# A change to a kernel

A Trainium2 kernel in raw Bass. Each change is traced through the code before it is run; then its result is given, and at the end why.

## The inputs

From the reference program:

~~~python
D_MODEL = 1024
BATCH = 1
SEQ = 128
DEPTH = 2
DEC_BATCH = 1
DEC_SEQ = 256
PAST_LEN = 128
GRID_W = 64
N_HEADS = 8
N_KV_HEADS = 2
HEAD_DIM = 64
GQA_GROUP = N_HEADS // N_KV_HEADS
AXIS_ROPE_DIM = HEAD_DIM // 2
ROPE_THETA = 10000.0
Q_BLOCK = 128
ATT_Q = N_HEADS * HEAD_DIM
ATT_KV = N_KV_HEADS * HEAD_DIM
CONV_CH = 512
CONV_K = 31
FOURIER_GROUPS = 4
FOURIER_GROUP_CH = 128
FOURIER_CH = FOURIER_GROUPS * FOURIER_GROUP_CH
SGU_GROUPS = 4
SGU_GROUP_CH = 128
SGU_CH = SGU_GROUPS * SGU_GROUP_CH
CHUNK = 128
FFN_DIM = 2816
N_SUBLAYERS = 3
N_MOD = 3 * N_SUBLAYERS
EVEN_IN = ATT_Q + 2 * ATT_KV + 2 * CONV_CH
EVEN_OUT = ATT_Q + CONV_CH
ODD_IN = FOURIER_CH + 2 * SGU_CH
ODD_OUT = FOURIER_CH + SGU_CH
N_EVEN = (DEPTH + 1) // 2
N_ODD = DEPTH // 2
RMS_EPS = 1e-6
LN_EPS = 1e-5
kernel_name = 'hybrid_diffusion_prefix_trunk_step'
_drawn_inputs = setup_inputs
def setup_inputs(seed: int = 0) -> dict:
    key = jax.random.key(seed)
    ks = jax.random.split(key, 25)
    def nrm(k, shape, s):
        return jax.random.normal(k, shape, jnp.float32) * s
    return {
        'x_prompt': nrm(ks[0], (BATCH, SEQ, D_MODEL), 1.0),
        'x_sample': nrm(ks[1], (DEC_BATCH, DEC_SEQ, D_MODEL), 1.0),
        'cache_k': nrm(ks[2], (DEC_BATCH, N_EVEN, PAST_LEN, N_KV_HEADS, HEAD_DIM), 1.0),
        'cache_v': nrm(ks[3], (DEC_BATCH, N_EVEN, PAST_LEN, N_KV_HEADS, HEAD_DIM), 1.0),
        'c': nrm(ks[4], (DEC_BATCH, D_MODEL), 1.0),
        'c_ctx': nrm(ks[5], (D_MODEL,), 1.0),
        'w_mod': nrm(ks[6], (DEPTH, D_MODEL, N_MOD * D_MODEL), 0.3 * D_MODEL ** -0.5),
        'b_mod': nrm(ks[7], (DEPTH, N_MOD * D_MODEL), 0.01),
        'norm_g': 1.0 + nrm(ks[8], (DEPTH, N_SUBLAYERS, D_MODEL), 0.05),
        'ffn_w_in': nrm(ks[9], (DEPTH, 2, D_MODEL, 2 * FFN_DIM), D_MODEL ** -0.5),
        'ffn_w_out': nrm(ks[10], (DEPTH, 2, FFN_DIM, D_MODEL), FFN_DIM ** -0.5),
        'ev_w_in': nrm(ks[11], (N_EVEN, D_MODEL, EVEN_IN), D_MODEL ** -0.5),
        'ev_w_out': nrm(ks[12], (N_EVEN, EVEN_OUT, D_MODEL), EVEN_OUT ** -0.5),
        'q_norm_g': 1.0 + nrm(ks[13], (N_EVEN, HEAD_DIM), 0.05),
        'k_norm_g': 1.0 + nrm(ks[14], (N_EVEN, HEAD_DIM), 0.05),
        'conv_w': nrm(ks[15], (N_EVEN, CONV_K, CONV_CH), CONV_K ** -0.5),
        'conv_b': nrm(ks[16], (N_EVEN, CONV_CH), 0.01),
        'conv_norm_g': 1.0 + nrm(ks[17], (N_EVEN, CONV_CH), 0.05),
        'conv_norm_b': nrm(ks[18], (N_EVEN, CONV_CH), 0.01),
        'od_w_in': nrm(ks[19], (N_ODD, D_MODEL, ODD_IN), D_MODEL ** -0.5),
        'od_w_out': nrm(ks[20], (N_ODD, ODD_OUT, D_MODEL), ODD_OUT ** -0.5),
        'sgu_norm_g': 1.0 + nrm(ks[21], (N_ODD, SGU_CH), 0.05),
        'sgu_norm_b': nrm(ks[22], (N_ODD, SGU_CH), 0.01),
        'sgu_w': nrm(ks[23], (N_ODD, SGU_GROUPS, CHUNK, CHUNK), CHUNK ** -0.5),
        'sgu_b': 1.0 + nrm(ks[24], (N_ODD, SGU_GROUPS, CHUNK), 0.01),
    }
def setup_inputs(seed=0):
    import zlib
    import numpy as np
    out = dict(_drawn_inputs(seed))
    spreads = {}
    factors = {'cache_k': 8.0,
     'cache_v': 8.0,
     'b_mod': 3.836,
     'q_norm_g': 8.0,
     'conv_b': 8.0,
     'conv_norm_g': 8.0,
     'conv_norm_b': 8.0,
     'sgu_norm_g': 8.0,
     'sgu_norm_b': 8.0,
     'sgu_b': 8.0}
    for name, (base, spread) in spreads.items():
        noise = np.random.default_rng([zlib.crc32(name.encode()), seed]).standard_normal(out[name].shape)
        drawn = base * np.exp(spread * noise) if base else spread * noise
        out[name] = __import__('jax').numpy.asarray(drawn.astype(out[name].dtype))
    for name, factor in factors.items():
        out[name] = (out[name] * factor).astype(out[name].dtype)
    return out
~~~

## The kernel

This version passes the check below. Parts that the changes do not touch are left out, as marked.

~~~python
from contextlib import ExitStack
import numpy as np
import concourse.bass as bass
import concourse.mybir as mybir
FP32 = mybir.dt.float32
F32R = mybir.dt.float32r
ALU = mybir.AluOpType
ACT = mybir.ActivationFunctionType
AX = mybir.AxisListType
P = 128
D_MODEL, CTX, LAT, PAST = 1024, 128, 256, 128
TOK = CTX + LAT
TT = TOK // P
SEGS = [(0, 0, CTX), (1, CTX, TOK)]
# ... lines 15 to 17 left out
HEADS, KV_HEADS, HD = 8, 2, 64
QT = HEADS * HD // P
GRID_W, THETA = 64, 10000.0
CONV_CH, CONV_K = 512, 31
CT = CONV_CH // P
# ... lines 23 to 37 left out
RING = 4
MRING = 5
TRING = 6
STEP_TILES = [1, 2, 1, 2]
UNIT = 2048
# ... lines 43 to 65 left out
XT_N = TOK + 16
STAGE_BYTES = 2 * FT * TOK * 4
A_BMOD, A_NORM_G, A_ROWS = 0, MODT, MODT + N_SUB * KT
B_BMOD, B_CONV_B = 0, MODT
B_CN_G, B_CN_B, B_SN_G, B_SN_B = (B_CONV_B + CT * i for i in range(1, 5))
# ... lines 71 to 77 stand in the diff
    t = np.arange(LAT)
    row, col = (t // GRID_W).astype(np.float32), (t % GRID_W).astype(np.float32)
    half = HD // 2
    freq = (1.0 / np.float32(THETA) ** (np.arange(0, half, 2, dtype=np.float32) / np.float32(half))).astype(np.float32)
    ang = np.concatenate([row[:, None] * freq, col[:, None] * freq], axis=-1)
    cos = np.repeat(np.cos(ang), 2, axis=1).T
    sin = np.repeat(np.sin(ang), 2, axis=1).T * np.tile([-1.0, 1.0], half)[:, None]
    rope = np.concatenate([swap, np.tile(cos, (2, 1)), np.tile(sin, (2, 1))], axis=1)
# ... lines 86 to 95 stand in the diff
    def column_tiles(u, w, tiles):
        for h, t in enumerate(tiles):
            units[u, :, h] = w[:, t * P:(t + 1) * P].reshape(KT, P, P).transpose(1, 0, 2).reshape(P, HALF)
    def out_block(u, w, kt0, d0):
        for h in range(2):
            block = w[(kt0 + 2 * h) * P:(kt0 + 2 * h + 2) * P, d0 * P:(d0 + 4) * P]
            units[u, :, h] = block.reshape(2, P, 4 * P).transpose(1, 0, 2).reshape(P, HALF)
    for s in (0, 2, 3, 5):
# ... lines 104 to 106 left out
        for t in range(FFN_OUT_UNITS):
            rows = ffn_w_out[layer, which, 2 * t * P:(2 * t + 2) * P]
            units[UNIT0[s] + FT + t] = rows.reshape(2, P, HALF).transpose(1, 0, 2)
    a0 = HEADS * HD // P + 2 * KV_HEADS * HD // P
    tiles = [(a0, a0 + CT), (4, 5), (0, 1), (2, 3), (a0 + 1, a0 + CT + 1), (a0 + 2, a0 + CT + 2), (a0 + 3, a0 + CT + 3)]
    for j, pair in enumerate(tiles):
# ... lines 113 to 122 stand in the diff
    return units.reshape(UNITS, P, UNIT)
def modulation_pairs(w_mod):
    w = w_mod[0, :, 0:2 * D_MODEL].reshape(KT, P, 2, KT, P).transpose(3, 1, 0, 2, 4)
    return np.ascontiguousarray(w, dtype=np.float32).reshape(KT, P, UNIT)
def columns(*vectors):
    return np.ascontiguousarray(np.concatenate([np.asarray(v, np.float32).reshape(-1, P) for v in vectors]).T)
def modulation_rows(w_mod):
    w = w_mod.transpose(0, 2, 1).reshape(2 * MODT, P, D_MODEL)[FIRST_TILES:]
    return np.ascontiguousarray(w, dtype=np.float32)
def build(nc, cache_k, cache_v, c, c_ctx, sgu_w, sgu_b, k_ident, k_rope, k_fourier, w_units, w_pairs, w_rows,
          x_cols, cond_cols, cols_a, cols_b, conv_cols, sgu_rows, conv_quads, y_cols, new_cache_k, new_cache_v):
    ctx = ExitStack()
    with ctx:
        def sb(name, shape, dt=FP32, stack=ctx):
            return stack.enter_context(nc.sbuf_tensor(name, shape, dt))
        def sem(name):
            return ctx.enter_context(nc.semaphore(name))
# ... lines 140 to 142 left out
        w_lo = sb("w_lo", [P, RING, UNIT], F32R)
        w_hi = sb("w_hi", [P, RING, UNIT], F32R)
        m_raw = sb("m_raw", [P, MRING, UNIT])
        x = sb("x", [P, KT, TOK])
        a_hi = sb("a_hi", [P, KT, TOK], F32R)
        a_lo = sb("a_lo", [P, KT, TOK], F32R)
# ... lines 149 to 172 left out
        pick_half = sb("pick_half", [P, 2], stack=r)
        rot = sb("rot", [P, QT + 1, LAT], stack=r)
        kdup = sb("kdup", [P, KV_HEADS, TOK + PAST], stack=r)
        ck_nat = sb("ck_nat", [P, P], stack=r)
        v_nat = sb("v_nat", [P, TT + 1, P], stack=r)
        k_nat = sb("k_nat", [P, P], stack=r)
        q = ExitStack()
        qk_wide = sb("qk_wide", [P, 2 * TT, HD], stack=q)
        q.close()
        prob = sb("prob", [P, 2, TOK], stack=r)
        prob_t = sb("prob_t", [P, 2, TOK], stack=r)
        smax = sb("smax", [P, HEADS * TT], stack=r)
        smaxn = sb("smaxn", [P, HEADS * TT], stack=r)
        ssum = sb("ssum", [P, HEADS * TT], stack=r)
        srec = sb("srec", [P, HEADS * TT], stack=r)
        r.close()
# ... lines 189 to 199 stand in the diff
        bs = sb("bs", [P, CT, P], stack=r)
        r.close()
        sb("stage_room", [P, STAGE_BYTES // 4])
        ident = sb("ident", [P, P])
        ones = sb("ones", [P, P])
# ... lines 205 to 219 left out
        stat = sb("stat", [P, 32])
# ... lines 221 to 223 left out
        n_rms = sb("n_rms", [P, TOK])
        ps = ctx.enter_context(nc.psum_tensor("ps", [P, 8, 512], FP32))
        raw_in = [sem(f"raw_in{i}") for i in range(RING)]
        hi_done = sem("hi_done")
        lo_done = sem("lo_done")
        unit_done = sem("unit_done")
# ... lines 230 to 250 left out
        dve_self = sem("dve_self")
        acc_done = sem("acc_done")
        xt_hi_done, xt_ready, rms_copied, raw_scaled = (sem(n) for n in ("xt_hi_done", "xt_ready", "rms_copied", "raw_scaled"))
# ... lines 254 to 266 left out
        mix_hi, mix_ready = sem("mix_hi"), sem("mix_ready")
        quad_in = [sem(f"quad_in{i}") for i in range(CT - DVE_TILES)]
        quad_ready, quad_used, quad_out, half_scaled = (
            sem(n) for n in ("quad_ready", "quad_used", "quad_out", "half_scaled"))
        ln_mean_done, ln_xc, ln_sq, ln_stat, ln_ms, ln_root, ln_diag, ln_bc, ln_y = (
            sem(n) for n in ("ln_mean_done", "ln_xc", "ln_sq", "ln_stat", "ln_ms", "ln_root",
                             "ln_diag", "ln_bc", "ln_y"))
# ... lines 274 to 282 stand in the diff
        def probs(m):
            return e_sig if m % 2 else prob
        def conv_sum():
            return padded[:, 0, 0:CONV_N]
        def mod_rows(b):
# ... lines 288 to 291 left out
            return mod_rows(TRING + 2)
        def swapped():
            return m_raw[:, 1, 0:(QT + 1) * LAT].rearrange("p (j t) -> p j t", t=LAT)
        def quad_x(i):
# ... lines 296 to 301 stand in the diff
        def _(sp):
            def load_unit(u, i=0):
                sp.wait_ge(unit_done, u + 1 + RING * i)
                sp.dma_start(w_raw[:, slot(u), :].unsqueeze(1),
                             w_units[bass.ds(u + i * RING, 1)].rearrange("u p n -> p u n")).then_inc(raw_in[slot(u)], 16)
# ... lines 307 to 313 left out
            def load_ffn(s):
                u0, n = UNIT0[s], TILE0[s]
                if s == 0:
# ... lines 317 to 324 left out
                    for dst, src in ((vec_b[:], cols_b), (conv_wt[:], conv_cols), (quad_wt[:], conv_quads)):
                        sp.dma_start(dst, src).then_inc(vectors_in, 16)
                    sp.wait_ge(mod_used, MRING)
                    for cnd, src in enumerate((c_ctx.unsqueeze(0), c)):
                        sp.dma_start(cond_row(cnd), src.to_broadcast([P, D_MODEL])).then_inc(rows_in, 16)
# ... lines 330 to 336 left out
                done = 0
# ... lines 338 to 362 left out
            sp.wait_ge(unit_done, RING + UNIT0[1])
            def swap(lo, hi, done):
                for o in range(2):
                    sp.dma_start(swapped()[o:P:2, lo:hi, :], qk[1 - o:P:2, lo:hi, CTX:]).then_inc(done, 16)
            for dst, src in ((rope[:], k_rope), (ck_nat[:], cache_k[0, 0].rearrange("t g d -> t (g d)")),
                             (v_nat[:, TT, :], cache_v[0, 0].rearrange("t g d -> t (g d)"))):
                sp.dma_start(dst, src).then_inc(e_in, 16)
            for n in range(5, M0_UNITS):
# ... lines 371 to 374 left out
                if n == 7:
                    sp.wait_ge(qk_copied, QT + 2)
# ... lines 377 to 408 left out
        def _(pool):
# ... lines 410 to 450 left out
        def _(act):
# ... lines 452 to 457 left out
            def split(u, i=0):
                act.wait_ge(raw_in[slot(u)], 16 * (u // RING + 1) + 16 * i)
                act.wait_ge(unit_done, u + 1 + RING * i)
                nc.scalar.activation(w_hi[:, slot(u), :], w_raw[:, slot(u), :], ACT.Copy).then_inc(hi_done, 1)
            def preload(n, func):
                nc.scalar.activation(warm[:, n:n + 1], ones[:, 0:1], func)
            def norm_stats(n):
# ... lines 465 to 476 left out
                nc.scalar.activation(stat[:, 4:4 + TT], ps[:, 0, 0:TT], ACT.Sqrt, scale=1.0 / D_MODEL,
                                     bias=eps[:]).then_inc(root_done, 1)
            def norm(n, d0=0, d1=KT):
                for d in range(d0, d1):
                    for cnd, lo, hi in SEGS:
                        act.wait_ge(full_done, 2 * (KT * n + d) + cnd + 1)
                        nc.scalar.activation(a_hi[:, d, lo:hi], n_full[:, d, lo:hi], ACT.Identity,
                                             bias=m_shift[:, n, d, cnd:cnd + 1]).then_inc(a_hi_done, 1)
            def raw_norm(n, u0):
# ... lines 486 to 488 left out
                def high(d):
                    act.wait_ge(x_ready, KT * n + d + 1)
                    for cnd, lo, hi in SEGS:
                        ins = nc.scalar.activation(xt_hi[:, d, lo:hi], x[:, d, lo:hi], ACT.Copy,
                                                   scale=m_scale[:, n, d, cnd:cnd + 1])
# ... lines 494 to 501 left out
                nc.scalar.activation(stat[:, 4:4 + TT], ps[:, SUM_BANK_RAW, 0:TT], ACT.Sqrt, scale=1.0 / D_MODEL,
                                     bias=eps[:]).then_inc(root_done, 1)
# ... lines 504 to 509 left out
            def ffn(s):
                u0, f = UNIT0[s], FFN_AT[s]
                def raw_step(t):
                    act.wait_ge(raw_scaled, RAW_AT[s] + t + 1)
                    act.wait_ge(h_ready, FT * f + t + 1)
                    for cnd, lo, hi in SEGS:
                        at = V_COLS + 4 * t + cnd
# ... lines 517 to 565 left out
            def quad_evict(i):
                j = QUAD_TILES[i]
                act.wait_ge(quad_used, QUADS * (i + 1))
                nc.scalar.activation(conv[:, j, :], ps[:, 1, 0:CONV_N], ACT.Identity,
                                     bias=vec_b[:, B_CONV_B + j:B_CONV_B + j + 1]).then_inc(quad_out, 1)
            def qkv_evict(n):
                act.wait_ge(unit_done, RING + u + n + 1)
                for h in range(2):
# ... lines 574 to 576 left out
                    src = ps[:, QKV_BANK[n] + h, 0:TOK]
# ... lines 578 to 602 left out
            nc.scalar.activation(stat_row[:, 0:30], stat[:, 0:30], ACT.Sqrt).then_inc(qk_root, 1)
# ... lines 604 to 608 left out
            for g in range(KV_HEADS):
                for o in range(2):
                    nc.scalar.activation(kdup[o * HD:(o + 1) * HD, g, 0:TOK], qk[g * HD:(g + 1) * HD, QT, :],
                                         ACT.Copy, scale=HD ** -0.5).then_inc(kdup_done, 1)
            act.wait_ge(e_t, 2)
            nc.scalar.activation(k_nat[:], ps[:, 3, 0:P], ACT.Copy).then_inc(e_tc, 1)
# ... lines 615 to 619 left out
            def mix_high(j):
                act.wait_ge(pv_done, TT * (j + 1))
                nc.scalar.activation(a_hi[:, j, :], ps[:, 0, 0:TOK], ACT.Copy).then_inc(mix_hi, 1)
            def width(m):
                return CTX if m % TT == 0 else LAT + PAST
            def flipped_copy(m):
                if m:
                    act.wait_ge(pv_done, m)
                for h in range(2):
                    act.wait_ge(pt_done, 2 * m + h + 1)
                    nc.scalar.activation(prob_t[:, h, 0:width(m)], ps[:, 6 + h, 0:width(m)], ACT.Copy).then_inc(pt_copied, 1)
            for m in range(PAIR_STEPS):
# ... lines 632 to 636 left out
                for h in range(2):
                    n = 2 * m + h
                    ins = nc.scalar.activation(probs(m)[:, h, 0:width(m)], ps[:, SCORE_BANK[m % 2] + h, 0:width(m)], ACT.Exp,
                                               bias=smaxn[:, n:n + 1], scale=stat_row[:, n:n + 1], accum_out=ssum[:, n:n + 1])
# ... lines 641 to 646 left out
                nc.scalar.activation(probs(m)[:, 0, 0:width(m)], probs(m)[:, 0, 0:width(m)], ACT.Copy,
                                     scale=srec[:, 2 * m:2 * m + 1]).then_inc(prob_done, 1)
# ... lines 649 to 655 left out
            def layer_norm_root(m, src):
# ... lines 657 to 661 left out
                nc.scalar.activation(stat_row[:, 0:TT], stat[:, 0:TT], ACT.Sqrt).then_inc(ln_root, 1)
            layer_norm_root(0, qk)
            preload(8, ACT.Silu)
            for j in range(CT):
                act.wait_ge(ln_y, j + 1)
                nc.scalar.activation(qk[:, j, :], qk_sq[:, j, :], ACT.Silu, bias=vec_b[:, B_CN_B + j:B_CN_B + j + 1],
                                     scale=vec_b[:, B_CN_G + j:B_CN_G + j + 1]).then_inc(ln_out, 1)
                act.wait_ge(ln_out, j + 1)
                nc.scalar.activation(a_hi[:, QT + j, :], qk[:, j, :], ACT.Copy).then_inc(mix_hi, 1)
# ... lines 671 to 676 left out
            raw_norm(3, UNIT0[3])
            ffn(3)
            u = UNIT0[4]
            raw_norm(4, u)
            for j in range(CT):
# ... lines 682 to 693 stand in the diff
                act.wait_ge(ln_xc, CT + tt + 1)
                nc.scalar.activation(o_vn[:, tt, :], o_v[:, tt, :], ACT.Square,
# ... lines 696 to 724 stand in the diff
            raw_norm(5, UNIT0[5])
            ffn(5)
        @block.vector
        def _(dve):
            self_n = [0]
            def mark(ins):
                ins.then_inc(dve_self, 1)
                self_n[0] += 1
                return self_n[0]
            def split(u, i=0):
                dve.wait_ge(hi_done, u + 1 + RING * i)
                nc.vector.tensor_tensor(w_lo[:, slot(u), :], w_raw[:, slot(u), :], w_hi[:, slot(u), :].bitcast(FP32),
                                        ALU.subtract).then_inc(lo_done, 1)
# ... lines 738 to 742 left out
            def first_modulation(k):
                dve.wait_ge(cols_done, k + 1)
                nc.vector.tensor_scalar(m_shift[:, 0, k, :], ps[:, 7, 0:2], vec_a[:, A_BMOD + k:A_BMOD + k + 1], None, ALU.add)
                nc.vector.tensor_scalar(m_scale[:, 0, k, :], ps[:, 7, 2:4], scale_bias[:, k:k + 1],
                                        vec_a[:, A_NORM_G + k:A_NORM_G + k + 1], ALU.add, ALU.mult).then_inc(first_mods, 1)
            def mod_tile(n, i=0):
# ... lines 749 to 752 left out
                for cnd, out, done in ((0, row_products(), half_used), (1, mod_rows(n % TRING), tile_used)):
                    nc.vector.scalar_tensor_tensor(
                        out, mod_rows(n % TRING), 1.0, cond_row(cnd), ALU.mult, ALU.mult,
                        accum_out=mod_cols[:, bass.ds(FIRST_TILES + n + step * i, 1), cnd]).then_inc(done, 1)
            def mod_ready(tiles):
                dve.wait_ge(tile_used, TRING + tiles - FIRST_TILES)
            def bias(s, which):
                layer, m = s // 3, 3 * (s % 3) + which
                v, base = (vec_a, A_BMOD) if layer == 0 else (vec_b, B_BMOD)
# ... lines 762 to 765 left out
            def modulation_in(s):
                mod_ready((3 * s + 2) * KT)
                mark(nc.vector.tensor_tensor(m_shift[:, s], raw_mod(s, 0), bias(s, 0), ALU.add))
                dve.wait_ge(dve_self, mark(nc.vector.tensor_tensor(m_scale[:, s], raw_mod(s, 1), bias(s, 1), ALU.add)))
                g = vec_a[:, A_NORM_G + s * KT:A_NORM_G + (s + 1) * KT].unsqueeze(2).to_broadcast([P, KT, 2])
                dve.wait_ge(dve_self, mark(nc.vector.scalar_tensor_tensor(
                    m_scale[:, s], m_scale[:, s], 1.0, g, ALU.add, ALU.mult)))
            def modulation_gate(s):
                mod_ready(3 * (s + 1) * KT)
                n = mark(nc.vector.tensor_tensor(m_gate[:, s], raw_mod(s, 2), bias(s, 2), ALU.add))
                dve.wait_ge(dve_self, n)
                if s % 3 != 1:
                    dve.wait_ge(dve_self, mark(nc.vector.tensor_scalar(m_gate[:, s], m_gate[:, s], 0.5, None, ALU.mult)))
# ... lines 779 to 785 left out
            def inverse_rms(n):
                dve.wait_ge(root_done, n + 1)
                nc.vector.reciprocal(stat[:, 8:8 + TT], stat[:, 4:4 + TT]).then_inc(rms_done, 1)
            def scaled(n, d):
                for cnd, lo, hi in SEGS:
# ... lines 791 to 795 left out
                    nc.vector.scalar_tensor_tensor(n_full[:, d, lo:hi], root,
                                                   m_scale[:, n, d, cnd:cnd + 1], x[:, d, lo:hi],
                                                   ALU.mult, ALU.mult).then_inc(full_done, 1)
# ... lines 799 to 843 left out
            def ffn(s):
                u0, f, n = UNIT0[s], FFN_AT[s], TILE0[s]
                def raw_steps():
# ... lines 847 to 852 left out
                    for t in range(2):
                        dve.wait_ge(dve_self, ups[t])
                        dve.wait_ge(silu_done, FT * f + t + 1)
                        for cnd, lo, hi in SEGS:
                            at = V_COLS + 4 * t + 2 + cnd
# ... lines 858 to 882 left out
                done = 0
                for rounds, with_tiles in ROUNDS[s]:
                    with dve.Fori(0, rounds) as i:
                        for b in range(RING):
                            at = n + sum(STEP_TILES[:b])
# ... lines 888 to 1028 left out
            def attention(m):
                width = CTX if m % TT == 0 else LAT + PAST
                bank = SCORE_BANK[m % 2]
                dve.wait_ge(score_done, m + 1)
                at = slice(2 * m, 2 * m + 2)
                dve.wait_ge(dve_self, mark(nc.vector.tensor_reduce(smax[:, at], ps[:, bank:bank + 2, 0:width], axis=AX.X,
                                                                   op=ALU.max)))
                nc.vector.scalar_tensor_tensor(smaxn[:, at], smax[:, at], -1.0, stat_row[:, at], ALU.mult,
                                               ALU.mult).then_inc(max_done, 1)
# ... lines 1038 to 1040 left out
            def scale_second(m):
                width = CTX if m % TT == 0 else LAT + PAST
                dve.wait_ge(rec_done, m + 1)
                nc.vector.tensor_scalar(probs(m)[:, 1, 0:width], probs(m)[:, 1, 0:width], srec[:, 2 * m + 1:2 * m + 2], None,
                                        ALU.mult).then_inc(half_scaled, 1)
            def mix_low(j, src):
                dve.wait_ge(mix_hi, j + 1)
                nc.vector.tensor_tensor(a_lo[:, j, :], src, a_hi[:, j, :].bitcast(FP32), ALU.subtract).then_inc(mix_ready, 1)
# ... lines 1049 to 1055 left out
            for m in range(PAIR_STEPS):
# ... lines 1057 to 1064 left out
                if m == PAIR_STEPS - 2:
                    dve.wait_ge(conv_done, DVE_TILES)
                    a = mark(nc.vector.tensor_tensor(conv_sum(), conv[:, 0, :], conv[:, 2, :], ALU.add))
                    dve.wait_ge(dve_self, a)
                    dve.wait_ge(quad_out, 1)
                    a = mark(nc.vector.tensor_tensor(conv_sum(), conv_sum(), conv[:, 1, :], ALU.add))
            dve.wait_ge(dve_self, a)
            dve.wait_ge(quad_out, 2)
            nc.vector.tensor_tensor(conv_sum(), conv_sum(), conv[:, 3, :], ALU.add).then_inc(conv_summed, 1)
# ... lines 1074 to 1081 left out
            def layer_norm_scale(m, sums, diag):
                dve.wait_ge(ln_stat, m + 1)
                nc.vector.tensor_scalar(stat[:, 0:TT], sums, 1.0 / CONV_CH, LN_EPS, ALU.mult, ALU.add).then_inc(ln_ms, 1)
                dve.wait_ge(ln_root, m + 1)
                dve.wait_ge(dve_self, mark(nc.vector.reciprocal(stat[:, 8:8 + TT], stat_row[:, 0:TT])))
# ... lines 1087 to 1094 left out
            for j in range(CT):
                nc.vector.tensor_tensor(qk_sq[:, j, :].rearrange("p (a b) -> p a b", a=TT),
                                        qk[:, j, :].rearrange("p (a b) -> p a b", a=TT),
                                        ps[:, 1:1 + TT, TOK:], ALU.mult).then_inc(ln_y, 1)
            for j in range(CT):
                mix_low(QT + j, qk[:, j, :])
# ... lines 1101 to 1104 left out
            def mixed(d):
                if d % 4 < 3:
                    dve.wait_ge(y_done, (KT - 1) + (d // 4) * 3 + d % 4 + 1)
                else:
                    dve.wait_ge(unit_done, RING + UNIT0[1] + 10 + d // 4)
                residual(1, d)
            raw_boundary(2, mixed)
            ffn(2)
            ffn(3)
# ... lines 1114 to 1120 stand in the diff
            for tt in range(TT):
                nc.vector.tensor_scalar(o_v[:, tt, :], o_v[:, tt, :], stat[:, 4 + tt:5 + tt], None, ALU.add).then_inc(ln_xc, 1)
            split(u + 5)
            dve.wait_ge(ln_sq, CT + TT)
            nc.vector.tensor_scalar(stat[:, 8:8 + TT], stat[:, 8:8 + TT], 1.0 / CONV_CH, LN_EPS, ALU.mult, ALU.add
# ... lines 1126 to 1128 left out
            dve.wait_ge(dve_self, mark(nc.vector.reciprocal(stat[:, 12:12 + TT], stat_row[:, 0:TT])))
            for tt in range(TT):
                a = mark(nc.vector.scalar_tensor_tensor(o_vn[:, tt, :], o_v[:, tt, :], stat[:, 12 + tt:13 + tt], o_g[:, 0, :],
                                                        ALU.mult, ALU.mult))
                dve.wait_ge(dve_self, a)
# ... lines 1134 to 1142 stand in the diff
                                                 ps[:, SGU_BANK[g], 0:TOK].rearrange("p (a b) -> p a b", a=TT),
                                                 bs[:, g:g + 1, :].to_broadcast([P, TT, P]), ALU.add))
                dve.wait_ge(dve_self, a)
                nc.vector.tensor_tensor(o_sq[:, g, :], o_sq[:, g, :], o_u[:, g, :], ALU.mult).then_inc(o_bias, 1)
            for g in range(CT):
# ... lines 1148 to 1159 stand in the diff
            split(u + 11)
            modulation_in(5)
            def mixed_again(d):
                if d % 4 < 3:
                    dve.wait_ge(y_done, 3 * (KT - 1) + 6 + (d // 4) * 3 + d % 4 + 1)
                else:
                    dve.wait_ge(unit_done, RING + u + 9 + d // 4)
# ... lines 1167 to 1170 left out
        def _(pe):
            mm = nc.tensor.matmul
            def three(out, whi, wlo, mhi, mlo, start, stop):
                mm(out, whi, mhi, start=start, stop=False)
                mm(out, whi, mlo, start=False, stop=False)
# ... lines 1176 to 1178 left out
            def in_unit(u, banks, i=0, within={}, n=None):
                pe.wait_ge(lo_done, RING + u + 1 + RING * i)
                for k in range(KT):
                    if n:
                        pe.wait_ge(a_ready, KT * n + k + 1)
                    if k in within:
                        within[k]()
                    for h in range(2):
                        ins = three(ps[:, banks + h, 0:TOK], tile_of(w_hi, u, h * KT + k), tile_of(w_lo, u, h * KT + k),
                                    a_hi[:, k, :], a_lo[:, k, :], k == 0, k == KT - 1)
                ins.then_inc(unit_done, 1)
            def first_unit(u, banks, n):
                for k in range(KT):
                    pe.wait_ge(a_ready, KT * n + k + 1)
                    if k == 0:
                        pe.wait_ge(lo_done, RING + u + 1)
# ... lines 1195 to 1197 left out
                ins.then_inc(unit_done, 1)
            def raw_units(u, n):
                for m in range(2):
                    pe.wait_ge(lo_done, RING + u + m + 1)
                pe.wait_ge(x_ready, KT * n + 4)
                for k in range(KT):
                    pe.wait_ge(xt_ready, KT * (n - 2) + k + 1)
                    for m in range(2):
# ... lines 1206 to 1208 left out
                        if k == KT - 1:
                            ins.then_inc(unit_done, 1)
# ... lines 1211 to 1306 left out
            def proj_out(u, kt0, d0, last, ready, order=range(4), beside={}):
                pe.wait_ge(lo_done, RING + u + 1)
                for n, d in enumerate(order):
                    for k in range(4):
                        if n == 0:
                            pe.wait_ge(mix_ready, ready + k + 1)
                        at = k * 4 + d
                        ins = three(ps[:, d0 + d, 0:TOK], tile_of(w_hi, u, at), tile_of(w_lo, u, at),
                                    a_hi[:, kt0 + k, :], a_lo[:, kt0 + k, :], not last and k == 0, last and k == 3)
                    if last:
                        ins.then_inc(y_done if d < 3 else unit_done, 1)
                    if n in beside:
                        beside[n]()
                if not last:
                    ins.then_inc(unit_done, 1)
            def proj_out_by_row(u, kt0, d0, ready):
                pe.wait_ge(lo_done, RING + u + 1)
                for k in range(4):
                    pe.wait_ge(mix_ready, ready + k + 1)
                    for d in range(4):
                        at = k * 4 + d
# ... lines 1328 to 1448 left out
            def values(m):
# ... lines 1450 to 1452 left out
                if tt == 0 and j >= 1:
                    pe.wait_ge(mix_ready, j)
# ... lines 1455 to 1476 left out
            def variances(m, sq, bank):
                pe.wait_ge(ln_added, (CT - 1) * (m + 1))
                token_sums(ps[:, bank, :], sq[:, 0, :], 0, True).then_inc(ln_stat, 1)
# ... lines 1480 to 1488 left out
            def spread_beside():
                pe.wait_ge(ln_diag, 1)
                for tt in range(TT):
                    ins = mm(ps[:, 1 + tt, TOK:], ones[:], e_diag[:, tt, :], start=False, stop=False, skip_group_check=True)
                ins.then_inc(ln_bc, 1)
            proj_out(u + 7, 0, 0, False, 0, (2, 3, 1, 0), {0: means_beside})
            pe.wait_ge(ln_xc, CT)
            proj_out(u + 8, 0, 4, False, 0, (1, 2, 3, 0), {0: variances_beside, 1: spread_beside})
            pe.wait_ge(ln_y, CT)
            proj_out_by_row(u + 9, 4, 0, QT)
            proj_out(u + 10, 4, 4, True, QT)
            ffn(2)
            ffn(3)
# ... lines 1502 to 1565 stand in the diff
            proj_out(u + 9, 0, 4, True, 3 * QT)
# ... lines 1567 to 1577 stand in the diff
ADDED = KT - 2
SUMMED = [0, ADDED - 1] + [ADDED - 1 + (KT - 1) * n for n in range(1, 5)]
SUM_BANK_RAW, BC_BANK_RAW = 6, 7
RAW_AT = {2: 0, 3: 2, 4: 4, 5: 8}
V_COLS = 16
BUSY_OPENING = 22
IDLE_BANK, BUSY_SUMS, BUSY_SPREAD = 1, 2, 6
SCORE_BANK = [4, 2]
PAIR_STEPS = QT * TT
# ... lines 1587 to 1628 left out
~~~

## The check

Each version is built for the chip and then run in the instruction-level simulator with its race detector on. The run must end, and the outputs must be finite and agree with the reference within bounds. A version can fail by a data race, a semaphore race, a deadlock, NaN or inf, wrong values, a read of memory that it has not written, or a refusal by the build. The simulator fills memory that was never written with NaN and refuses most reads of bytes that still belong to an earlier tile.

## Change 1, to the kernel above

~~~diff
--- before.py
+++ after.py
@@ -71,7 +71,8 @@
 B_QG = B_CONV_B + 5 * CT
 B_KG, B_ROWS = B_QG + 1, B_QG + 2
 R_SWAP, R_COS, R_SIN, R_N = 0, P, P + LAT, P + 2 * LAT
-F_CH, F_LAT, F_CTX, F_N = 0, 2 * P, 2 * P + 4 * LAT, 2 * P + 4 * LAT + 2 * P
+F_CH, F_LAT, F_CTX, F_N = 0, 2 * P, 2 * P + 2 * LAT, 2 * P + 2 * LAT + CTX
+EVEN = {LAT: LAT // 2 + 1, CTX: CTX // 2 + 1}
 def shape_constants():
     ident = np.eye(P, dtype=np.float32)
     swap = ident.reshape(P // 2, 2, P)[:, ::-1].reshape(P, P)
@@ -86,10 +87,12 @@
     def dft(n):
         a = 2 * np.pi * (np.outer(np.arange(n), np.arange(n)) % n) / n
         return np.cos(a), np.sin(a)
+    def half_dft(n):
+        c, s = dft(n)
+        return np.concatenate([c[:, :n // 2 + 1], s[:, 1:n // 2]], axis=1)
     cc, cs = dft(P)
-    lc, ls = dft(LAT)
-    lat = np.concatenate([lc[0:P], -ls[0:P], lc[P:], -ls[P:]], axis=1)
-    fourier = np.concatenate([cc, cs, lat, cc, -cs], axis=1)
+    lat = half_dft(LAT)
+    fourier = np.concatenate([cc, -cs, lat[0:P], lat[P:], half_dft(CTX)], axis=1)
     return (ident, np.ascontiguousarray(rope, dtype=np.float32), np.ascontiguousarray(fourier, dtype=np.float32))
 def weight_units(ffn_w_in, ffn_w_out, ev_w_in, ev_w_out, od_w_in, od_w_out):
     units = np.empty((UNITS, P, 2, HALF), np.float32)
@@ -113,10 +116,11 @@
         column_tiles(UNIT0[1] + j, ev_w_in[0], pair)
     for j, (kt0, d0) in enumerate(((0, 0), (0, 4), (4, 0), (4, 4))):
         out_block(UNIT0[1] + CT + 3 + j, ev_w_out[0], kt0, d0)
-    for j, base in ((0, 0), (1, 2), (4, 4), (5, 6)):
+    for j, base in ((0, 4), (1, 6)):
         column_tiles(UNIT0[4] + j, od_w_in[0], (base, base + 1))
-    for j in range(2):
-        rows = od_w_in[0, 4 * j * P:4 * (j + 1) * P, 2 * CONV_CH:3 * CONV_CH]
+    for j in range(4):
+        part = 2 if j < 2 else 0
+        rows = od_w_in[0, 4 * (j % 2) * P:4 * (j % 2 + 1) * P, part * CONV_CH:(part + 1) * CONV_CH]
         units[UNIT0[4] + 2 + j] = rows.reshape(4, P, CONV_CH).transpose(1, 0, 2).reshape(P, 2, HALF)
     for j, (kt0, d0) in enumerate(((4, 4), (4, 0), (0, 0), (0, 4))):
         out_block(UNIT0[4] + 6 + j, od_w_out[0], kt0, d0)
@@ -189,11 +193,12 @@
         r = ExitStack()
         o_g = sb("o_g", [P, 2, CONV_CH], stack=r)
         o_v = sb("o_v", [P, TT, CONV_CH], stack=r)
-        o_f = sb("o_f", [P, CT, TOK], stack=r)
         o_u = sb("o_u", [P, CT, TOK], stack=r)
+        o_f = sb("o_f", [P, TT, CONV_CH], stack=r)
         o_sq = sb("o_sq", [P, CT, TOK], stack=r)
         o_vn = sb("o_vn", [P, TT, CONV_CH], stack=r)
-        o_z = sb("o_z", [P, TT, 2 * CONV_CH], stack=r)
+        o_half = sb("o_half", [P, CT, TOK], stack=r)
+        o_four = sb("o_four", [P, CT, TOK], stack=r)
         fourier = sb("fourier", [P, F_N], stack=r)
         ws_nat = sb("ws_nat", [P, CT, P], stack=r)
         ws_t = sb("ws_t", [P, CT, P], stack=r)
@@ -274,9 +279,9 @@
         ln_out = sem("ln_out")
         conv_summed, v_copied, rows_ready = sem("conv_summed"), sem("v_copied"), sem("rows_ready")
         ln_added = sem("ln_added")
-        o_in, o_copied, o_t, o_tc, o_z_done, o_z_copied, o_sgu, o_bias, o_four = (
-            sem(n) for n in ("o_in", "o_copied", "o_t", "o_tc", "o_z_done", "o_z_copied", "o_sgu", "o_bias",
-                             "o_four"))
+        o_in, o_copied, o_t, o_tc, f_copied, half_done, half_copied, o_sgu, o_bias = (
+            sem(n) for n in ("o_in", "o_copied", "o_t", "o_tc", "f_copied", "half_done", "half_copied", "o_sgu", "o_bias"))
+        dft_done, even_copied, four_done = sem("dft_done"), sem("even_copied"), sem("four_done")
         block = ctx.enter_context(nc.Block())
         def slot(u):
             return u % RING
@@ -296,6 +301,20 @@
             return m_raw[:, i, 0:GROUPS * QUAD_N].rearrange("p (g n) -> p g n", g=GROUPS)
         def quad_w(i):
             return m_raw[:, 2, i * UNIT // 2:(i + 1) * UNIT // 2].rearrange("p (q c) -> p q c", c=COND_GROUP)
+        def even_part(g, n):
+            lo = LAT if n == CTX else 0
+            return o_half[:, g:g + DFT_GROUPS[n], lo:lo + EVEN[n]]
+        def odd_part(g, n):
+            lo = LAT if n == CTX else 0
+            return o_half[:, g:g + DFT_GROUPS[n], lo + EVEN[n]:lo + n]
+        def dft_out(job, odd):
+            g, n = DFTS[job]
+            lo, width = (DFT_GROUPS[n] * EVEN[n], n // 2 - 1) if odd else (0, EVEN[n])
+            return ps[:, DFT_BANK[job], lo:lo + DFT_GROUPS[n] * width].rearrange("p (a b) -> p a b", b=width)
+        def four_part(job):
+            g, n = DFTS[job]
+            lo = CTX if n == LAT else 0
+            return o_four[:, g:g + DFT_GROUPS[n], lo:lo + n]
         def first_pair(k):
             return m_raw[:, k, :] if k < MRING else p_raw[:, k - MRING, :]
         @block.sync
@@ -682,12 +701,12 @@
                 act.wait_ge(raw_scaled, RAW_AT[4] + j + 1)
                 for cnd, lo, hi in SEGS:
                     at = V_COLS + 2 * j + cnd
-                    ins = nc.scalar.activation(o_f[:, j, lo:hi], o_f[:, j, lo:hi], ACT.Identity, bias=stat[:, at:at + 1])
+                    ins = nc.scalar.activation(o_u[:, j, lo:hi], o_u[:, j, lo:hi], ACT.Identity, bias=stat[:, at:at + 1])
                 ins.then_inc(o_copied, 1)
             split(u + 4)
             act.wait_ge(unit_done, RING + u + 4)
             for tt in range(TT):
-                nc.scalar.activation(o_v[:, tt, :], ps[:, V_BANK + tt, :], ACT.Copy,
+                nc.scalar.activation(o_v[:, tt, :], ps[:, V_BANK[tt], :], ACT.Copy,
                                      accum_out=stat[:, tt:tt + 1]).then_inc(v_copied, 1)
             split(u + 5)
             for tt in range(TT):
@@ -696,29 +715,26 @@
                                      accum_out=stat[:, 8 + tt:9 + tt]).then_inc(ln_sq, 1)
             act.wait_ge(ln_ms, 2)
             nc.scalar.activation(stat_row[:, 0:TT], stat[:, 8:8 + TT], ACT.Sqrt).then_inc(ln_root, 1)
-            def u_evict(j):
-                act.wait_ge(unit_done, RING + u + j + 1)
-                for h in range(2):
-                    nc.scalar.activation(o_u[:, 2 * (j - 4) + h, :], ps[:, U_BANK[j] + h, 0:TOK], ACT.Copy).then_inc(o_copied, 1)
             split(u + 6)
-            u_evict(4)
+            split(u + 7)
             act.wait_ge(o_t, 1)
             nc.scalar.activation(ws_t[:], ps[:, WS_BANK, :].rearrange("p (a b) -> p a b", a=CT), ACT.Copy).then_inc(o_tc, 1)
-            split(u + 7)
-            u_evict(5)
-            for n in range(2 * TT):
-                act.wait_ge(o_z_done, n + 1)
-                nc.scalar.activation(o_z[:, n // 2, (n % 2) * 512:(n % 2 + 1) * 512], ps[:, O_ZBANK[n], :],
-                                     ACT.Copy).then_inc(o_z_copied, 1)
-            split(u + 8)
+            act.wait_ge(unit_done, RING + u + 6)
+            for tt in range(TT):
+                nc.scalar.activation(o_f[:, tt, :], ps[:, F_BANK[tt], :], ACT.Copy).then_inc(f_copied, 1)
             for g in range(CT):
                 act.wait_ge(o_bias, g + 1)
                 nc.scalar.activation(a_hi[:, CT + g, :], o_sq[:, g, :], ACT.Copy).then_inc(mix_hi, 1)
+                act.wait_ge(half_done, g + 1)
+                nc.scalar.activation(o_half[:, g, :], ps[:, HALF_BANK[g], 0:TOK], ACT.Copy).then_inc(half_copied, 1)
+            for job, (_, n) in enumerate(DFTS):
+                act.wait_ge(dft_done, job + 1)
+                nc.scalar.activation(four_part(job)[:, :, 0:EVEN[n]], dft_out(job, False), ACT.Copy,
+                                     scale=float(n * P) ** -0.5).then_inc(even_copied, 1)
+            split(u + 8)
+            act.wait_ge(four_done, len(DFTS))
             for g in range(CT):
-                act.wait_ge(o_four, g + 1)
-                for _, lo, hi in SEGS:
-                    nc.scalar.activation(a_hi[:, g, lo:hi], ps[:, FOUR_BANK[g], lo:hi], ACT.Copy,
-                                         scale=float((hi - lo) * P) ** -0.5).then_inc(mix_hi, 1)
+                nc.scalar.activation(a_hi[:, g, :], o_four[:, g, :], ACT.Copy).then_inc(mix_hi, 1)
             split(u + 9)
             split(u + 10)
             split(u + 11)
@@ -1114,7 +1130,7 @@
             u = UNIT0[4]
             raw_norm(4, u)
             for j in range(CT):
-                nc.vector.tensor_tensor(o_f[:, j, :], ps[:, j, 0:TOK], n_rms[:], ALU.mult).then_inc(raw_scaled, 1)
+                nc.vector.tensor_tensor(o_u[:, j, :], ps[:, j, 0:TOK], n_rms[:], ALU.mult).then_inc(raw_scaled, 1)
             split(u + 4)
             dve.wait_ge(v_copied, TT)
             dve.wait_ge(dve_self, mark(nc.vector.tensor_scalar(stat[:, 4:4 + TT], stat[:, 0:TT], -1.0 / CONV_CH, None, ALU.mult)))
@@ -1134,9 +1150,8 @@
                 nc.vector.tensor_tensor(o_vn[:, tt, :], o_vn[:, tt, :], o_g[:, 1, :], ALU.add).then_inc(ln_out, 1)
             split(u + 6)
             split(u + 7)
-            split(u + 8)
             dve.wait_ge(o_in, 16 * (2 + CT))
-            dve.wait_ge(o_copied, 8)
+            dve.wait_ge(o_copied, CT)
             for g in range(CT):
                 dve.wait_ge(o_sgu, g + 1)
                 a = mark(nc.vector.tensor_tensor(o_sq[:, g, :].rearrange("p (a b) -> p a b", a=TT),
@@ -1148,12 +1163,19 @@
                 dve.wait_ge(mix_hi, 2 * QT + g + 1)
                 nc.vector.tensor_tensor(a_lo[:, CT + g, :], o_sq[:, g, :], a_hi[:, CT + g, :].bitcast(FP32),
                                         ALU.subtract).then_inc(mix_ready, 1)
+            split(u + 8)
+            for job, (_, n) in enumerate(DFTS):
+                dve.wait_ge(even_copied, job + 1)
+                out, scale = four_part(job), float(n * P) ** -0.5
+                even = out[:, :, 1:n // 2]
+                a = mark(nc.vector.scalar_tensor_tensor(out[:, :, n - 1:n // 2:-1], dft_out(job, True), -scale, even,
+                                                        ALU.mult, ALU.add))
+                dve.wait_ge(dve_self, a)
+                nc.vector.scalar_tensor_tensor(even, dft_out(job, True), scale, even, ALU.mult, ALU.add).then_inc(four_done, 1)
             for g in range(CT):
-                dve.wait_ge(mix_hi, 2 * QT + CT + 2 * g + 2)
-                for _, lo, hi in SEGS:
-                    ins = nc.vector.scalar_tensor_tensor(a_lo[:, g, lo:hi], ps[:, FOUR_BANK[g], lo:hi], float((hi - lo) * P) ** -0.5,
-                                                         a_hi[:, g, lo:hi].bitcast(FP32), ALU.mult, ALU.subtract)
-                ins.then_inc(mix_ready, 1)
+                dve.wait_ge(mix_hi, 2 * QT + CT + g + 1)
+                nc.vector.tensor_tensor(a_lo[:, g, :], o_four[:, g, :], a_hi[:, g, :].bitcast(FP32),
+                                        ALU.subtract).then_inc(mix_ready, 1)
             modulation_gate(4)
             split(u + 9)
             split(u + 10)
@@ -1502,64 +1524,52 @@
             u = UNIT0[4]
             raw_units(u, 4)
             pe.wait_ge(rms_copied, 3)
-            def value_unit(q):
-                pe.wait_ge(lo_done, RING + u + 2 + q + 1)
+            def row_unit(v, q, banks):
+                pe.wait_ge(lo_done, RING + v + 1)
                 for k in range(4):
                     kt = 4 * q + k
                     pe.wait_ge(a_ready, KT * 4 + kt + 1)
-                    whi, wlo = (w[:, slot(u + 2 + q), k * CONV_CH:(k + 1) * CONV_CH] for w in (w_hi, w_lo))
+                    whi, wlo = (w[:, slot(v), k * CONV_CH:(k + 1) * CONV_CH] for w in (w_hi, w_lo))
                     for tt in range(TT):
                         tok = slice(tt * P, (tt + 1) * P)
-                        out = ps[:, V_BANK + tt, :]
+                        out = ps[:, banks[tt], :]
                         mm(out, a_hi[:, kt, tok], whi, start=kt == 0, stop=False)
                         mm(out, a_hi[:, kt, tok], wlo, start=False, stop=False)
                         ins = mm(out, a_lo[:, kt, tok], whi, start=False, stop=kt == KT - 1)
                 ins.then_inc(unit_done, 1)
-            value_unit(0)
-            value_unit(1)
+            row_unit(u + 2, 0, V_BANK)
+            row_unit(u + 3, 1, V_BANK)
             pe.wait_ge(raw_scaled, RAW_AT[4] + CT)
-            in_unit(u + 4, U_BANK[4])
+            row_unit(u + 4, 0, F_BANK)
             pe.wait_ge(o_in, 16 * (2 + CT))
             for g in range(CT):
                 ins = nc.tensor.transpose(ps[:, WS_BANK, g * P:(g + 1) * P], ws_nat[:, g, :], ident[:])
             ins.then_inc(o_t, 1)
-            in_unit(u + 5, U_BANK[5])
+            row_unit(u + 5, 1, F_BANK)
             pe.wait_ge(v_copied, TT)
-            pe.wait_ge(o_copied, CT)
-            for n in range(2 * TT):
-                tt, h = n // 2, n % 2
-                if O_ZBANK[n] == WS_BANK:
-                    pe.wait_ge(o_tc, 1)
-                elif O_ZBANK[n] < V_BANK:
-                    pe.wait_ge(o_copied, CT + 2)
-                for gg in range(2):
-                    ins = mm(ps[:, O_ZBANK[n], gg * 2 * P:(gg + 1) * 2 * P], o_f[:, 2 * h + gg, tt * P:(tt + 1) * P],
-                             fourier[:, F_CH:F_CH + 2 * P], start=True, stop=True)
-                ins.then_inc(o_z_done, 1)
+            pe.wait_ge(o_tc, 1)
             pe.wait_ge(ln_out, CT + TT)
-            pe.wait_ge(o_copied, 2 * CT)
             for g in range(CT):
-                if SGU_BANK[g] in O_ZBANK:
-                    pe.wait_ge(o_z_copied, O_ZBANK.index(SGU_BANK[g]) + 1)
                 for tt in range(TT):
                     ins = mm(ps[:, SGU_BANK[g], tt * P:(tt + 1) * P], o_vn[:, tt, g * P:(g + 1) * P], ws_t[:, g, :],
                              start=True, stop=True)
                 ins.then_inc(o_sgu, 1)
-            pe.wait_ge(o_z_copied, 2 * TT)
+            pe.wait_ge(f_copied, TT)
             for g in range(CT):
-                out = ps[:, FOUR_BANK[g], :]
-                for cs in range(2):
-                    z = slice(g * 2 * P + cs * P, g * 2 * P + (cs + 1) * P)
-                    mm(out[:, 0:CTX], o_z[:, 0, z], fourier[:, F_CTX + cs * P:F_CTX + (cs + 1) * P],
-                       start=cs == 0, stop=cs == 1)
-                for cs in range(2):
-                    z = slice(g * 2 * P + cs * P, g * 2 * P + (cs + 1) * P)
-                    for lt in range(2):
-                        at = F_LAT + (2 * lt + cs) * LAT
-                        ins = mm(out[:, CTX:TOK], o_z[:, 1 + lt, z], fourier[:, at:at + LAT],
-                                 start=cs == 0 and lt == 0, stop=cs == 1 and lt == 1)
-                ins.then_inc(o_four, 1)
-            proj_out(u + 6, 4, 4, False, 2 * QT, beside={1: lambda: pe.wait_ge(mix_ready, 3 * QT + 2)})
+                out, ch = ps[:, HALF_BANK[g], :], slice(g * P, (g + 1) * P)
+                mm(out[:, 256:TOK], o_f[:, 0, ch], fourier[:, F_CTX:F_CTX + CTX], start=True, stop=True)
+                for lt in range(2):
+                    ins = mm(out[:, 0:256], o_f[:, 1 + lt, ch], fourier[:, F_LAT + lt * LAT:F_LAT + (lt + 1) * LAT],
+                             start=lt == 0, stop=lt == 1)
+                ins.then_inc(half_done, 1)
+            for job, (g, n) in enumerate(DFTS):
+                pe.wait_ge(half_copied, g + DFT_GROUPS[n])
+                if DFT_BANK[job] in SGU_BANK:
+                    pe.wait_ge(o_bias, SGU_BANK.index(DFT_BANK[job]) + 1)
+                mm(dft_out(job, False), fourier[:, F_CH:F_CH + P], even_part(g, n), start=True, stop=True)
+                mm(dft_out(job, True), fourier[:, F_CH + P:F_CH + 2 * P], odd_part(g, n), start=True,
+                   stop=True).then_inc(dft_done, 1)
+            proj_out(u + 6, 4, 4, False, 2 * QT)
             pe.wait_ge(mix_ready, 3 * QT + CT)
             proj_out(u + 7, 4, 0, False, 2 * QT)
             proj_out(u + 8, 0, 0, True, 3 * QT)
@@ -1567,11 +1577,12 @@
             ffn(5)
 FFN_AT = {0: 0, 2: 1, 3: 2, 5: 3}
 M_Y = {0: 0, 2: 6, 3: 6, 5: 12}
-V_BANK, WS_BANK = 4, 7
-U_BANK = {4: 0, 5: 2}
-O_ZBANK = [4, 5, 6, 7, 0, 1]
-SGU_BANK = [2, 3, 4, 5]
-FOUR_BANK = [6, 7, 0, 1]
+V_BANK, F_BANK, WS_BANK = [4, 5, 6], [7, 0, 1], 2
+SGU_BANK = [3, 4, 5, 6]
+HALF_BANK = [2, 7, 0, 1]
+DFT_GROUPS = {LAT: 2, CTX: CT}
+DFTS = [(0, LAT), (2, LAT), (0, CTX)]
+DFT_BANK = [2, 0, 3]
 GLU_BANK = [0, 2, 4, 6]
 QKV_BANK = {1: 2, 2: 4, 3: 0}
 BC_BANK_K = 7
~~~

### Trace

1. Hunks in order.
 - Constants: `F_CTX, F_N` shrink; `EVEN` added.
 - `fourier`: now `cc, -cs`, two half-DFT blocks for the latent, one for the context.
 - `weight_units`: units u, u+1 take tiles 4..7; u+2, u+3 take part 2; u+4, u+5 take part 0.
 - Buffers: `o_f` becomes token-major and trades places with `o_u`; `o_z` becomes `o_half` and `o_four`.
 - Semaphores: `o_z_done`, `o_z_copied` and semaphore `o_four` go; `f_copied, half_done, half_copied, dft_done, even_copied, four_done` arrive.
 - Helpers `even_part`, `odd_part`, `dft_out`, `four_part`.
 - ACT: bias into `o_u`, copies of `o_f`, `o_half` and even bins, then one high split per group.
 - DVE: `o_u` scaling, `split(u + 8)` moved, odd bins, low split.
 - PE: `row_unit`, half transforms, DFT jobs, `proj_out` wait dropped.
 - Bank tables rewritten.

2. Constant widths. F_LAT = 256, F_CTX = 256 + 512 = 768, F_N = 896. The array has 128 + 128 + 256 + 256 + 128 = 896 columns. `half_dft(256)` is 129 cosines and 127 sines; `half_dft(128)` is 65 and 63. The offsets agree.

3. Space. The stage tensors are 4096 (`o_g`) + 7 × 6144 + 3584 (`fourier`) + 3 × 2048 = 56832 bytes, against STAGE_BYTES = 2·22·384·4 = 67584. The old set was 59392. `ws_nat` starts 2560 bytes earlier; the load and its wait are in left-out lines, so the guard of the load is not visible, though it must already cover `fourier` just below it.

4. Does the algebra hold? Half pass: lhsT `o_f[:, tt, ch]` is token × channel, the moving operand is token × bin, so the output is channel × bin, latent in 0:256, context in 256:384. `even_part` takes 0:129 or 256:321, `odd_part` 129:256 or 321:384. Channel pass: cc·Xc and −cs·Xs, whose sum is the real part at bin k and whose difference is bin n−k. DVE writes the mirror first, `out[:, :, n - 1:n // 2:-1]` with `-scale`: n=256 gives bins 255..129, 127 of them, paired with `even` 1..127. Only then is `even` updated in place, after `dve.wait_ge(dve_self, a)`. Bins 0 and n/2 come from ACT. Scale (n·128)^-0.5 is applied to both halves. The values are right.

5. PSUM extents. Latent job: 2·129 = 258 plus 2·127 = 254, total 512 columns. Context job: 4·65 + 4·63 = 512. Each fits one bank exactly. The odd matmul's `start=True` clears written-bits over the whole bank, but the Trainium skill's PSUM page says only bits are cleared, and the even matmul is already a finished group. In the half pass the context group also closes before the latent group opens, and lt=1 accumulates with no start in between.

6. Bank reuse on PE, one bank at a time.
 - V_BANK 4,5,6: after `rms_copied` 3, as before for those banks.
 - F_BANK 7,0,1: after `raw_scaled` RAW_AT[4]+CT = 8, which closes DVE's reads of banks 0..3; bank 7, the raw broadcast bank, rests on `rms_copied`, whose copying lines are left out. The earlier version wrote bank 7 after the same wait.
 - WS_BANK 2: behind the same `raw_scaled` wait.
 - SGU 3,4,5,6: bank 3 by `raw_scaled`, 4..6 by `v_copied` TT.
 - HALF 2,7,0,1: bank 2 by `o_tc` 1, the rest by `f_copied` TT.
 - DFT 2,0,3: job 0 waits `half_copied` 0+2 = 2 (bank 2 is group 0); job 1 waits 2+2 = 4 (bank 0 is group 2); job 2 waits 4 and, since 3 is SGU_BANK[0], `o_bias` 1.

7. Does `proj_out(u + 6, …)` into banks 4..7 run ahead of SGU readers? The first write, bank 4 = SGU_BANK[1], waits `mix_ready` 2·QT+1 = 9. That increment comes from DVE's low split of group 0, which follows all four bias steps in DVE order, and every bias step has `dve.wait_ge(dve_self, a)` after its PSUM read. So all four reads are finished. Bank 7 was copied by `half_copied` 4. The dropped `beside` wait guarded the old Fourier banks 6,7, no longer used so. Next `pe.wait_ge(mix_ready, 3 * QT + CT)` = 16: 8 earlier, 4 SGU, 4 Fourier, so banks 0..3 are free of DFT readers.

8. ACT against DVE on one DFT bank: DVE reads the odd columns after `even_copied` job+1, which ACT raises after its read completes; `dft_done` sits on the odd matmul, which finishes after the even one, since the tensor page gives matmuls program order. No collision; jobs occupy distinct banks.

9. a_hi overwrites. ACT writes `a_hi[:, CT + g]` after `unit_done` RING+u+6, the finish of unit u+5, the last reader. Groups 0..3 are rewritten while `proj_out(u + 6)` reads kt 4..7 only. `mix_hi` for Fourier now steps by one: DVE waits 2·QT+CT+g+1 = 13..16, matching one increment per g.

10. `o_copied` now totals 4 and DVE waits `CT`. `o_u` is scaled by DVE, biased by ACT after `raw_scaled`, and read after `o_copied`. Its bias columns stat 16..23 come from the units in slots u, u+1, now the u weights, so they follow.

11. Is there a cycle? DVE `split(u + 8)` waits `hi_done` from ACT's `split(u + 8)`, which follows the three even copies. Those need `dft_done`, which needs `half_copied` 4 and `o_bias` 1; ACT's loop needs `o_bias` 1..4, all posted by DVE before its split. ACT next waits `four_done` 3, which DVE posts after its split. PE reaches the DFT jobs without `mix_ready`. ACT's `split(u + 8)` waits `unit_done` u+9, unit u+4. Earlier, ACT waits `o_t` after `split(u + 7)`; PE's transposes need only `lo_done` of u+4. `row_unit(u + 5)` needs DVE `split(u + 5)`, fed by ACT's, both ahead. It runs through.

12. Operand legality. Moving operand `o_half[:, 0:2, 0:129]` is a strided two-level pattern of 258 fp32 values, under 512. `scalar_tensor_tensor` has one PSUM and one SBUF tensor, as the PSUM page demands. The step −1 output is an element step along the partition. Whether the slicing front end takes a negative step is not shown by the printed lines.

13. First reads. `o_four` bins 0..n/2 come from ACT, n/2+1..n−1 from DVE, for contexts 0:128 and latents 128:384, all four groups: complete before `four_done` 3. `o_half` columns 0..383 are copied per group.

14. Weighing: no fault was met. The riskiest new access is the DFT bank reuse, closed by `pe.wait_ge(half_copied, g + DFT_GROUPS[n])` with the `o_bias` wait. The remaining doubts are the negative slice and left-out load lines. The forecast is a pass.

Verdict before the run: it passes the check (chance of passing: 84 in 100).

### Result

The version passed the check. It also gave the right result on a Trainium2 chip.

## Why change 1 passed

A near version failed with a data race:

~~~text
PsumBankConflict: PSUM bank conflict (core 0): Activation READ(ps) and the earlier PE WRITE(ps) both use PSUM bank 3, partitions 0-31, and nothing orders them: the earlier instruction is PE instruction #5933 and engine Activation is only synchronized with PE instructions through #5929.
Prior Instruction I-8309 :  PE Matmult out=[dt.float32@ps_set+1922:[[4096, 128], [1, 126]]] in=[dt.float32@o_half_set+1089:[[1536, 128], [384, 2], [1, 63]], dt.float32@fourier_set+128:[[896, 128], [1, 128]]] start_tensor_calc=True stop_tensor_calc=True tile_size=(128, 128) tile_position=(0, 0)  update:S[ctx_dft]++1
[cut]
~~~

From that version to this one (the hunks that bear on the fault; 2 others are left out):

~~~diff
--- before.py
+++ after.py
@@ -303,19 +302,18 @@
         def quad_w(i):
             return m_raw[:, 2, i * UNIT // 2:(i + 1) * UNIT // 2].rearrange("p (q c) -> p q c", c=COND_GROUP)
-        def even_part(g, n, src):
-            lo, hi = (256, 384) if n == CTX else (0, 256)
-            return src[:, g:g + 2, lo:lo + EVEN[n]]
-        def odd_part(g, n, src):
-            lo, hi = (256, 384) if n == CTX else (0, 256)
-            return src[:, g:g + 2, lo + EVEN[n]:hi]
-        def dft_out(g, n, odd):
-            if n == CTX:
-                bank, at = CTX_DFT_BANK, g // 2 * 256
-            else:
-                bank, at = LAT_DFT_BANK[g // 2], 0
-            lo, width = (2 * EVEN[n], n // 2 - 1) if odd else (0, EVEN[n])
-            return ps[:, bank, at + lo:at + lo + 2 * width].rearrange("p (a b) -> p a b", a=2)
-        def mirrored(g, lo, n):
-            return o_four[:, g:g + 2, lo + n - 1:lo + n // 2:-1]
+        def even_part(g, n):
+            lo = LAT if n == CTX else 0
+            return o_half[:, g:g + DFT_GROUPS[n], lo:lo + EVEN[n]]
+        def odd_part(g, n):
+            lo = LAT if n == CTX else 0
+            return o_half[:, g:g + DFT_GROUPS[n], lo + EVEN[n]:lo + n]
+        def dft_out(job, odd):
+            g, n = DFTS[job]
+            lo, width = (DFT_GROUPS[n] * EVEN[n], n // 2 - 1) if odd else (0, EVEN[n])
+            return ps[:, DFT_BANK[job], lo:lo + DFT_GROUPS[n] * width].rearrange("p (a b) -> p a b", b=width)
+        def four_part(job):
+            g, n = DFTS[job]
+            lo = CTX if n == LAT else 0
+            return o_four[:, g:g + DFT_GROUPS[n], lo:lo + n]
         def first_pair(k):
             return m_raw[:, k, :] if k < MRING else p_raw[:, k - MRING, :]
@@ -730,13 +728,11 @@
                 act.wait_ge(half_done, g + 1)
                 nc.scalar.activation(o_half[:, g, :], ps[:, HALF_BANK[g], 0:TOK], ACT.Copy).then_inc(half_copied, 1)
-            for g in range(0, CT, 2):
-                for n, done in ((LAT, lat_dft), (CTX, ctx_dft)):
-                    act.wait_ge(done, g // 2 + 1)
-                    lo = CTX if n == LAT else 0
-                    nc.scalar.activation(o_four[:, g:g + 2, lo:lo + EVEN[n]], dft_out(g, n, False), ACT.Copy,
-                                         scale=float(n * P) ** -0.5).then_inc(even_copied, 1)
+            for job, (_, n) in enumerate(DFTS):
+                act.wait_ge(dft_done, job + 1)
+                nc.scalar.activation(four_part(job)[:, :, 0:EVEN[n]], dft_out(job, False), ACT.Copy,
+                                     scale=float(n * P) ** -0.5).then_inc(even_copied, 1)
             split(u + 8)
+            act.wait_ge(four_done, len(DFTS))
             for g in range(CT):
-                act.wait_ge(four_done, g // 2 + 1)
                 nc.scalar.activation(a_hi[:, g, :], o_four[:, g, :], ACT.Copy).then_inc(mix_hi, 1)
             split(u + 9)
@@ -1569,11 +1563,11 @@
                              start=lt == 0, stop=lt == 1)
                 ins.then_inc(half_done, 1)
-            pe.wait_ge(o_bias, 1)
-            for g in range(0, CT, 2):
-                pe.wait_ge(half_copied, g + 2)
-                for n, done in ((LAT, lat_dft), (CTX, ctx_dft)):
-                    mm(dft_out(g, n, False), fourier[:, F_CH:F_CH + P], even_part(g, n, o_half), start=True, stop=True)
-                    mm(dft_out(g, n, True), fourier[:, F_CH + P:F_CH + 2 * P], odd_part(g, n, o_half), start=True,
-                       stop=True).then_inc(done, 1)
+            for job, (g, n) in enumerate(DFTS):
+                pe.wait_ge(half_copied, g + DFT_GROUPS[n])
+                if DFT_BANK[job] in SGU_BANK:
+                    pe.wait_ge(o_bias, SGU_BANK.index(DFT_BANK[job]) + 1)
+                mm(dft_out(job, False), fourier[:, F_CH:F_CH + P], even_part(g, n), start=True, stop=True)
+                mm(dft_out(job, True), fourier[:, F_CH + P:F_CH + 2 * P], odd_part(g, n), start=True,
+                   stop=True).then_inc(dft_done, 1)
             proj_out(u + 6, 4, 4, False, 2 * QT)
             pe.wait_ge(mix_ready, 3 * QT + CT)
@@ -1587,5 +1581,7 @@
 SGU_BANK = [3, 4, 5, 6]
 HALF_BANK = [2, 7, 0, 1]
-LAT_DFT_BANK, CTX_DFT_BANK = [2, 0], 3
+DFT_GROUPS = {LAT: 2, CTX: CT}
+DFTS = [(0, LAT), (2, LAT), (0, CTX)]
+DFT_BANK = [2, 0, 3]
 GLU_BANK = [0, 2, 4, 6]
 QKV_BANK = {1: 2, 2: 4, 3: 0}
~~~

The place most easily broken is an evacuation of a DFT bank by ACT or DVE while PE still writes that bank. `DFT_BANK = [2, 0, 3]` keeps it right. Each of the three `DFTS` jobs has its own bank, and `dft_done` is raised on the job's last matmul, so when ACT passes `act.wait_ge(dft_done, job + 1)` PE has no further write there until `proj_out`, which sits behind `mix_ready`.

In the near version both context pairs went to `CTX_DFT_BANK`, 3, at columns 0 and 256. The named PE write is at 1922 = 3·512 + 386, with 386 = 256 + 130, and reads `o_half` at 1089 = 2·384 + 256 + 65. It is therefore the odd matmul of g = 2, context. ACT had passed only `ctx_dft` 1. PE's wait for g = 2, `half_copied` 4, was met by copies ACT issued before its even copies, so nothing ordered the two. The ACT read is likely the g = 0 context copy; its operand is cut from the message.

The rule is the message's: same bank and partitions, unordered. The Trainium skill's PSUM page states it too, disjoint columns included. DVE's odd reads in the near version probably had the same gap, but those lines are among the hunks left out and no message names them. The `o_bias` 1 wait on bank 3 stands in both versions.

The trace in hindsight. The forecast was right, and for a real reason: step 8's "jobs occupy distinct banks", together with `dft_done` on the odd matmul, decides the case. Step 14 instead ranked bank reuse from earlier phases highest; those waits also stand, in other form, in the near version that failed.

Step 11 is false in "PE's transposes need only `lo_done` of u+4". They also stand behind `pe.wait_ge(raw_scaled, RAW_AT[4] + CT)`, which is 8, `a_ready` inside `row_unit`, and `pe.wait_ge(o_in, 16 * (2 + CT))`, which is 96.

Recounted and right: 56832 and 59392 bytes, 512 columns per job, `mix_hi` 13 to 16. Steps 3, 6 and 10 leaned on left-out lines for the stage load, bank 7's copy and the writers of the `stat` columns. The result settles the negative slice, which builds and runs.

To carry over. When several matmul jobs are packed into PSUM and evacuated by another engine job by job, check that no later job writes a bank whose earlier job is still being read; disjoint columns of one bank do not help.
